# A change to a kernel

A Trainium2 kernel in raw Bass. Each change is traced through the code before it is run; then its result is given, and at the end why.

## The inputs

From the reference program:

~~~python
D_MODEL = 1024
BATCH = 1
SEQ = 1024
DEPTH = 1
DEC_BATCH = 8
DEC_SEQ = 4
PAST_LEN = 256
PAGE_SIZE = 128
MIX_WIDTH = D_MODEL
ATTN_WIDTH = MIX_WIDTH // 2
REC_WIDTH = MIX_WIDTH - ATTN_WIDTH
A_HEADS = 4
A_HD = ATTN_WIDTH // (2 * A_HEADS)
A_VD = 2 * A_HD
R_HEADS = 4
R_DK = REC_WIDTH // R_HEADS
R_DV = REC_WIDTH // R_HEADS
REC_CHUNK = 64
N_BUCKETS = 32
MAX_DISTANCE = 128
D_FF = ((8 * D_MODEL // 3 + 127) // 128) * 128
CONV_W = 3
Q_BLOCK = 128
EPS = 1e-6
IN_COLS = 3 * ATTN_WIDTH + 4 * REC_WIDTH
SPLITS = [ATTN_WIDTH, 2 * ATTN_WIDTH, 3 * ATTN_WIDTH,
          3 * ATTN_WIDTH + REC_WIDTH, 3 * ATTN_WIDTH + 2 * REC_WIDTH, 3 * ATTN_WIDTH + 3 * REC_WIDTH]
kernel_name = 'hymba_diffattn_hgrn2_convglu_step'
_drawn_inputs = setup_inputs
def setup_inputs(seed: int = 0) -> dict:
    key = jax.random.key(seed)
    ks = jax.random.split(key, 24)
    n_pages = PAST_LEN // PAGE_SIZE
    used = DEC_BATCH * n_pages
    n_phys = used + max(1, used // 4)
    nrm = lambda k, s, sc: jax.random.normal(k, s, jnp.float32) * sc
    page_table = jax.random.permutation(ks[0], n_phys)[:used].reshape(DEC_BATCH, n_pages).astype(jnp.int32)
    return {
        'x_prompt': nrm(ks[1], (BATCH, SEQ, D_MODEL), 1.0),
        'x_sample': nrm(ks[2], (DEC_BATCH, DEC_SEQ, D_MODEL), 1.0),
        'cache_k': nrm(ks[3], (DEPTH, n_phys, PAGE_SIZE, A_HEADS, 2, A_HD), 1.0),
        'cache_v': nrm(ks[4], (DEPTH, n_phys, PAGE_SIZE, A_HEADS, A_VD), 1.0),
        'page_table': page_table,
        'state_hgrn': nrm(ks[5], (DEPTH, DEC_BATCH, R_HEADS, R_DK, R_DV), 0.3),
        'state_conv': nrm(ks[6], (DEPTH, DEC_BATCH, CONV_W - 1, D_FF), 1.0),
        'rel_bias': nrm(ks[7], (N_BUCKETS, A_HEADS), 0.5),
        'norm1_g': 1.0 + nrm(ks[8], (DEPTH, D_MODEL), 0.02),
        'w_in': nrm(ks[9], (DEPTH, D_MODEL, IN_COLS), D_MODEL ** -0.5),
        'qk_norm_g': 1.0 + nrm(ks[10], (DEPTH, 2, 2, A_HD), 0.02),
        'lambda_qk': nrm(ks[11], (DEPTH, 4, A_HD), 0.1),
        'subln_g': 1.0 + nrm(ks[12], (DEPTH, A_VD), 0.02),
        'hgrn_lb': nrm(ks[13], (DEPTH + 1, REC_WIDTH), 0.1),
        'hgrn_onorm_g': 1.0 + nrm(ks[14], (DEPTH, R_DV), 0.02),
        'w_out': nrm(ks[15], (DEPTH, MIX_WIDTH, D_MODEL), MIX_WIDTH ** -0.5),
        'norm2_g': 1.0 + nrm(ks[16], (DEPTH, D_MODEL), 0.02),
        'w_gate': nrm(ks[17], (DEPTH, D_MODEL, D_FF), D_MODEL ** -0.5),
        'w_up': nrm(ks[18], (DEPTH, D_MODEL, D_FF), D_MODEL ** -0.5),
        'conv_w': nrm(ks[19], (DEPTH, CONV_W, D_FF), CONV_W ** -0.5),
        'conv_b': nrm(ks[20], (DEPTH, D_FF), 0.01),
        'w_down': nrm(ks[21], (DEPTH, D_FF, D_MODEL), D_FF ** -0.5),
    }
def setup_inputs(seed=0):
    import zlib
    import numpy as np
    out = dict(_drawn_inputs(seed))
    spreads = {}
    factors = {'qk_norm_g': 2.815,
     'subln_g': 5.941,
     'hgrn_onorm_g': 7.491,
     'norm2_g': 2.835,
     'conv_b': 8.0}
    for name, (base, spread) in spreads.items():
        noise = np.random.default_rng([zlib.crc32(name.encode()), seed]).standard_normal(out[name].shape)
        drawn = base * np.exp(spread * noise) if base else spread * noise
        out[name] = __import__('jax').numpy.asarray(drawn.astype(out[name].dtype))
    for name, factor in factors.items():
        out[name] = (out[name] * factor).astype(out[name].dtype)
    return out
~~~

## The kernel

This version passes the check below. Parts that the changes do not touch are left out, as marked.

~~~python
import math
from contextlib import ExitStack
import numpy as np
import concourse.bass as bass
from concourse import mybir
F32 = mybir.dt.float32
F32R = mybir.dt.float32r
I32 = mybir.dt.int32
ALU = mybir.AluOpType
ACT = mybir.ActivationFunctionType
AX = mybir.AxisListType
P = 128
D = 1024
KC = D // P
# ... lines 15 to 17 left out
NS = NB * TS
TT = T + NS
NT = T // P
NPC = 3
PW = TT // NPC
H = 4
HD = 64
FW = H * P
PARTS = 7
# ... lines 27 to 36 left out
BW = 3 * P
NK = PAST + NS
W_SLOT = [0, 1, 0, 1, 0, 1, 2]
W_USES = [3, 3, 1]
W_NTH = [0, 0, 1, 1, 2, 2, 0]
W_BACK = [3, 3, 2, 2, 2, 2, 7]
# ... lines 43 to 49 stand in the diff
def piece(n):
    return slice(n * PW, (n + 1) * PW)
class Chain:
    def __init__(self, sem):
        self.sem, self.n = sem, 0
    def of(self, eng):
        self.eng = eng
        return self
    def __call__(self, ins):
        ins.then_inc(self.sem, 1)
        self.n = self.n + 1
        self.eng.wait_ge(self.sem, self.n)
    def loop(self, count, per):
        return _ChainLoop(self, count, per)
# ... lines 64 to 78 left out
def open_memory(nc, ctx, sems):
    def sb(name, shape, dt=F32):
        return ctx.enter_context(nc.sbuf_tensor(name, shape, dt))
    def ps(name, shape):
        return ctx.enter_context(nc.psum_tensor(name, shape, F32))
    def sem(name):
        sems.append(nc.alloc_semaphore(name))
        return sems[-1]
    return sb, ps, sem
def clear_last(nc, keep):
# ... lines 89 to 95 stand in the diff
        dist = sb("dist", [33, BW])
        sdist = sb("sdist", [33, TS, NK])
        relrow = sb("relrow", [33, H, P])
        selrow = sb("selrow", [33, TS, P])
        smask = sb("smask", [P, 2, NK])
        skew = sb("skew_rows", [P, H, BW])
# ... lines 102 to 114 left out
        gsub = vector(keep, "subln_g")
        tables_in = sem("tables_in")
# ... lines 117 to 123 stand in the diff
        with nc.Block() as block:
            @block.sync
            def _(sp):
                sp.dma_start(rel[0:32, :], io["rel_bias"]).then_inc(tables_in, 16)
                sp.dma_start(dist[:, :], io["c_dist"]).then_inc(tables_in, 16)
                sp.dma_start(sdist[:, :, :], io["c_sdist"]).then_inc(tables_in, 16)
# ... lines 130 to 154 stand in the diff
                v = nc.vector
                v.memset(keep["ones"][:, :], 1.0)
                v.memset(keep["eps"][:, :], EPS)
                v.memset(selrow[:, :, :], 0.0)
                link(v.memset(rel[32:33, :], MASKED))
                dve.wait_ge(tables_in, 16 * TABLES)
                v.tensor_copy(relrow[:, :, :], rel[:, :].rearrange("p (h o) -> p h o", o=1).broadcast_to([33, H, P])).then_inc(rel_ready, 1)
                for t in range(TS):
                    for b in range(4):
                        out = selrow[:, t, 32 * b:32 * b + 32].rearrange("p (h m t) -> p h m t", h=H, m=2)[:, :, :, t]
                        src = rel[:, :].rearrange("p (h o) -> p h o", o=1).broadcast_to([33, H, 2])
# ... lines 166 to 193 left out
            def _(act):
                act.wait_ge(exp_wanted, 1)
                nc.scalar.activation(lexp[:, :], lsum[:, :], ACT.Exp).then_inc(exp_ready, 1)
                act.wait_ge(exp_wanted, 2)
                nc.scalar.activation(lbe[:, :, :], lbr[:, :, :], ACT.Exp).then_inc(exp_ready, 1)
            @block.tensor
            def _(pe):
                pe.wait_ge(tables_in, 16 * TABLES)
                nc.tensor.transpose(pvec[:, 0:NVEC], vrows[:, :], keep["ident"][0:NVEC, 0:NVEC]).then_inc(bias_ready, 1)
                pe.wait_ge(rel_ready, 1)
                for h in range(H):
                    nc.tensor.matmul(pb[:, h, 0:BW], relrow[:, h, :], dist[:, :], start=True, stop=True).then_inc(bias_ready, 1)
                pe.wait_ge(rel_ready, 1 + 4 * TS)
                for t in range(TS):
                    last = nc.tensor.matmul(psb[:, 0:NK], selrow[:, t, :], sdist[:, t, :], start=(t == 0), stop=(t == TS - 1))
                last.then_inc(bias_ready, 1)
# ... lines 210 to 217 left out
        last = nc.tensor.matmul(out, wlo[:, k, :], hi[:, k, :], start=False, stop=(k == chunks - 1))
    return last
def norm_squares(nc, act, src, sq, sq_ready, sq_used):
    for k in range(KC):
        if k >= 2:
            act.wait_ge(sq_used, k - 1)
        nc.scalar.activation(sq[:, k % 2, :], src[:, k, :], ACT.Square).then_inc(sq_ready, 1)
def norm_sums(nc, pe, ones, sq, ms, sq_ready, sq_used, ms_ready):
    for k in range(KC):
        pe.wait_ge(sq_ready, k + 1)
        for n in range(NPC):
            last = nc.tensor.matmul(ms[n][:, 0:PW], ones[:, :], sq[:, k % 2, piece(n)], start=(k == 0), stop=(k == KC - 1))
            if k == KC - 1:
                last.then_inc(ms_ready, 1)
        if k < KC - 1:
            last.then_inc(sq_used, 1)
def norm_inverse(nc, act, eps, ms, rb, ms_ready, rb_ready, link):
    for n in range(NPC):
        act.wait_ge(ms_ready, n + 1)
        last = nc.scalar.activation(rb[:, piece(n)], ms[n][:, 0:PW], ACT.Ln, bias=eps[:, 0:1], scale=1.0 / D)
    link(last)
    for n in range(NPC):
        nc.scalar.activation(rb[:, piece(n)], rb[:, piece(n)], ACT.Exp, scale=-0.5).then_inc(rb_ready, 1)
# ... lines 241 to 246 left out
def norm_low(nc, dve, src, gain, rb, hf, hh, hl, rb_ready, hf_ready, hi_ready, lo_ready):
    steps = [(n, k) for n in range(NPC) for k in range(KC)]
    def low(j):
        n, k = steps[j]
        dve.wait_ge(hi_ready, j + 1)
        nc.vector.tensor_tensor(hl[:, k, piece(n)], hf[:, j % NPC, :], hh[:, k, piece(n)].bitcast(F32), ALU.subtract).then_inc(lo_ready, 1)
    for j, (n, k) in enumerate(steps):
        if k == 0:
            dve.wait_ge(rb_ready, n + 1)
        if j >= NPC:
            dve.wait_ge(lo_ready, j - NPC + 1)
        nc.vector.scalar_tensor_tensor(hf[:, j % NPC, :], src[:, k, piece(n)], gain[:, k:k + 1], rb[:, piece(n)], ALU.mult, ALU.mult)\
          .then_inc(hf_ready, 1)
# ... lines 260 to 266 stand in the diff
        hh = sb("h_hi", [P, KC, TT], F32R)
        hl = sb("h_lo", [P, KC, TT], F32R)
# ... lines 269 to 279 stand in the diff
        KDT = rest[:, 0:(NT + 1) * P].rearrange("p (t c) -> p t c", c=P)
        ends = rest[:, (NT + 1) * P:(NT + 1) * P + NT + NB]
# ... lines 282 to 293 stand in the diff
        lo_ready = sem("lo_ready")
        raw_in = [sem(f"raw_in{s}") for s in range(3)]
# ... lines 296 to 299 left out
        qk_rb = sem("qk_rb")
# ... lines 301 to 315 left out
        w_view = io["w_in"][0].rearrange("(k p) (t h c) -> p t k h c", p=P, t=PARTS, h=H)
        W0, Z0, F0, R0, N0 = PARTS, NPC * PARTS, NPC, 1, 2 * NPC
# ... lines 318 to 329 left out
        with nc.Block() as block:
            @block.sync
            def _(sp):
                for s, n in ((w_ready, W0), (z_ready, Z0), (z_free, F0), (tr_free[0], R0), (tr_free[1], R0), (qk_normed, N0), (qk_rb, N0)):
                    sp.sem_inc(s, n)
# ... lines 335 to 346 stand in the diff
                with sp.Fori(0, H) as h:
                    def load(c):
                        sp.wait_ge(w_ready, split_at(h, c) - (W_BACK[c] - 1))
                        sp.dma_start(raw[:, W_SLOT[c], :, :], w_view[:, c, :, bass.ds(h, 1), :].rearrange("p k o c -> p k (o c)"))\
                          .then_inc(raw_in[W_SLOT[c]], 16)
                    def store(name, src, ready, value):
                        sp.wait_ge(ready, value)
                        sp.dma_start(io[name + "_d"][bass.ds(h, 1)].rearrange("o p t -> p (o t)"), src[:, :]).then_inc(stored[name], 16)
# ... lines 355 to 366 left out
                    store("k", ZK, qk_normed, normed(h, 1))
                    load(5)
                    store_tokens("kt", io["k_prompt"], io["k_sample"], 0)
                    store("rq", ZRQ, z_free, copied(h, 3, NPC - 1))
                    store_tokens("v", io["v_prompt"], io["v_sample"], 1)
                    load(6)
# ... lines 373 to 378 stand in the diff
                with link.loop(H, PARTS) as h:
                    for c in range(PARTS):
                        s = W_SLOT[c]
                        pool.wait_ge(raw_in[s], h * (16 * W_USES[s]) + 16 * (W_NTH[c] + 1))
                        pool.wait_ge(z_ready, h * (NPC * PARTS) + (Z0 + NPC * (c - W_BACK[c] + 1)))
                        split_weights(nc, keep["ones"][:, :], raw[:, s, :, :], whi[s][:, :, :], wlo[s][:, :, :], link).then_inc(w_ready, 1)
            @block.tensor
# ... lines 386 to 399 stand in the diff
                        if n == 0:
                            pe.wait_ge(w_ready, split_at(h, c) + 1)
# ... lines 402 to 404 left out
                        split_product(nc, zp[n][:, 0:PW], whi[s], wlo[s], hh[:, :, piece(n)], hl[:, :, piece(n)]).then_inc(z_ready, 1)
# ... lines 406 to 410 left out
                            nc.tensor.matmul(ms[n][:, 0:PW], keep["blk"][:, :], sq[:, i, piece(n)], start=True, stop=True).then_inc(qk_ms, 1)
                    def tokens(i, src, ready, value):
                        pe.wait_ge(ready, value)
                        for b, first, end, use in ((0, 0, 4, 2 * i), (1, 4, 8, i), (0, 8, 9, 2 * i + 1)):
                            pe.wait_ge(tr_free[b], h * TR_PER[b] + (use + R0))
                            for t in range(first, end):
                                rows = P if t < NT else NS
                                last = nc.tensor.transpose(tr[b][0:rows, (t - first) * P:(t - first + 1) * P], src[:, t * P:t * P + rows], keep["ident"][:, :])
# ... lines 419 to 423 left out
                    tokens(1, ZV, z_free, copied(h, 2, NPC - 1)), main(3, 2)
                    main(4, 0), main(4, 1), main(4, 2)
                    main(5, 0), main(5, 1), main(5, 2)
                    main(6, 0), tokens(2, ZRI, z_free, copied(h, 5, NPC - 1)), main(6, 1), tokens(3, KD, kd_ready, h + 1), main(6, 2)
            @block.scalar
# ... lines 429 to 444 stand in the diff
                        act.wait_ge(z_ready, summed(h, c, n))
                        return a(dst[:, piece(n)], zp[n][:, 0:PW], func)
                    def squared(c, n, dst):
                        copy(c, n, dst)
# ... lines 449 to 458 stand in the diff
                    free("k")
                    squared(1, 0, ZK)
                    inverse(0)
                    squared(1, 1, ZK), squared(1, 2, ZK)
                    free("v")
                    copy(2, 0, ZV).then_inc(z_free, 1)
# ... lines 465 to 489 left out
                    for name, src in (("ri", tm[:, 2]), ("kd", KDT)):
                        if name == "kd":
                            act.wait_ge(tr_free[0], token_major(h, 3))
                        act.dma_start(io[name + "_d"][bass.ds(h, 1)].rearrange("o p t c -> p (o t) c")[:, 0:NT, :], src[:, 0:NT, :]).then_inc(stored[name], 16)
                        act.dma_start(io[name + "_d"][bass.ds(h, 1)].rearrange("o p t c -> p (o t) c")[0:NS, NT, :], src[0:NS, NT, :]).then_inc(stored[name], 16)
                    act.dma_start(io["ends_d"][bass.ds(h, 1)].rearrange("o p t -> p (o t)"), ends).then_inc(stored["kd"], 16)
                    act.wait_ge(z_free, copied(h, 6, NPC - 1))
                    act.dma_start(io["rg_d"][bass.ds(h, 1)].rearrange("o p t -> p (o t)"), ZRG[:, :]).then_inc(stored["rg"], 16)
                for n in ("kk", "b", "qd", "kd", "ri", "rg"):
                    act.wait_ge(stored[n], STORES[n] * (H + 1))
# ... lines 500 to 509 stand in the diff
                dve.wait_ge(lo_ready, KC * NPC)
                with dve.Fori(0, H) as h:
                    def scale(i, z):
                        for n in range(NPC):
                            dve.wait_ge(qk_rb, h * (2 * NPC) + (N0 + NPC * i + n + 1))
                            v.scalar_tensor_tensor(z[:, piece(n)], z[:, piece(n)], vector(keep, "qk_norm_g")[:, i:i + 1], rb[:, i, piece(n)],
                                                   ALU.mult, ALU.mult).then_inc(qk_normed, 1)
                    def tokens(i, name, dst):
                        dve.wait_ge(stored[name], h * STORES[name] + STORES[name])
                        for b, first, end, use in ((0, 0, 4, 2 * i), (1, 4, 8, i), (0, 8, 9, 2 * i + 1)):
                            dve.wait_ge(tr_ready[b], h * TR_PER[b] + (use + 1))
                            rows = P if first < NT else NS
# ... lines 522 to 535 left out
                            last = v.tensor_tensor_scan(B[:, t:t + w], keep["ones"][:, 0:w], LF[:, t:t + w], 0.0, ALU.mult, ALU.add)
# ... lines 537 to 568 left out
        sb, ps, sem = open_memory(nc, ctx, keep["sems"])
# ... lines 570 to 649 left out
                def load(h):
                    p = h % 2
                    for ready, copies in ((early_in, ((Q[p][0:HD, 0, :], io["q_d"][h, 0:HD, 0:T]), (Q[p][HD:P, 1, :], io["q_d"][h, HD:P, 0:T]), (K[p][:, :], io["k_d"][h, :, 0:T]),
                                                      (B[p][:, :], io["b_d"][h]), (KK[p][:, :], io["kk_d"][h]), (RQ[p][:, :], io["rq_d"][h]))),
                                          (loaded, ((V[p][:, :, :], io["v_prompt"].rearrange("(t p) h c -> h p t c", p=P)[h]),
                                                    (KDT[p][:, 0:NT, :], io["kd_d"][h, :, 0:NT, :]), (KDT[p][0:NS, NT, :], io["kd_d"][h, 0:NS, NT, :]),
                                                    (RI[p][:, 0:NT, :], io["ri_d"][h, :, 0:NT, :]), (RI[p][0:NS, NT, :], io["ri_d"][h, 0:NS, NT, :]),
                                                    (QD[p][:, :], io["qd_d"][h]), (ends[p][:, :], io["ends_d"][h])))):
                        for dst, src in copies:
                            sp.dma_start(dst, src).then_inc(ready[p], 16)
# ... lines 660 to 739 left out
                                last = nc.tensor.transpose(trp[:, (j % 4) * P:(j % 4 + 1) * P], A[i % 2][:, j * P:(j + 1) * P], keep["ident"][:, :])
# ... lines 741 to 869 left out
                    def link(ins):
                        ins.then_inc(small, 1)
                        count[0] += 1
                        dve.wait_ge(small, h * SMALL + count[0])
# ... lines 874 to 973 left out
def samples(nc, io, keep, O, hh, hl, acc):
    with ExitStack() as ctx:
        sb, ps, sem = open_memory(nc, ctx, keep["sems"])
        pt = sb("pt", [1, 2 * NB], I32)
        flat = acc[:, :, :].rearrange("p k t -> p (k t)")
        pages = [flat[:, 2 * FW * i:2 * FW * (i + 1)].rearrange("p (g c) -> p g c", g=2) for i in range(6)]
        kp, vp = pages[0:2], pages[2:6]
# ... lines 981 to 986 stand in the diff
        QS = sb("QS", [P, H, NS])
        QZ = sb("QZ", [P, NB, H, 32])
# ... lines 989 to 1002 left out
        ms = opv + [ps("o_ms", [P, 512])]
# ... lines 1004 to 1007 left out
        o_in = [sem(f"o_in{j}") for j in range(H)]
        rg_in = [sem(f"rg_in{p}") for p in range(2)]
        sq_ready = sem("o_sq_ready")
        ms_ready = sem("o_ms_ready")
        ln_ready = sem("o_ln_ready")
        rb_ready = sem("o_rb_ready")
        on_ready = sem("on_ready")
        hi_ready = sem("o_hi_ready")
        o_clear = sem("o_clear")
# ... lines 1017 to 1029 left out
        with nc.Block() as block:
            @block.sync
            def _(sp):
# ... lines 1033 to 1044 left out
                for s in range(NB):
                    if 4 <= s < 6:
                        sp.wait_ge(tr_ready, 2 * (s + 2) + 2)
                    if s >= 6:
                        sp.wait_ge(pv_ready, s - 5)
                    for g in range(2):
# ... lines 1051 to 1056 stand in the diff
                def sums(j):
                    pe.wait_ge(sq_ready, j + 1)
                    for n in range(NPC):
                        if j:
                            pe.wait_ge(ln_ready, (j - 1) * NPC + n + 1)
                        mm(ms[n][:, 0:PW], keep["ones"][:, :], sq[:, j % 2, piece(n)], start=True, stop=True).then_inc(ms_ready, 1)
                for s in range(NB):
# ... lines 1064 to 1068 left out
                            last = nc.tensor.transpose(trs[g][:, h * P:(h + 1) * P], kp[s % 2][:, g, h * P:(h + 1) * P], keep["ident"][:, :])
# ... lines 1070 to 1075 left out
                    rows = slice(32 * (s % 4), 32 * (s % 4) + 32)
# ... lines 1077 to 1088 left out
                    nc.tensor.transpose(ptp[:, 0:P], sc[:, g, 0:P], keep["ident"][:, :])
                    nc.tensor.transpose(ptp[:, P:2 * P], sc[:, g, P:2 * P], keep["ident"][:, :])
                    nc.tensor.transpose(ptp[0:NS, 2 * P:3 * P], sc[:, g, PAST:NK], keep["ident"][:, :]).then_inc(pt_ready, 1)
                for g in range(2):
# ... lines 1093 to 1095 left out
                    for s in range(4 * g, 4 * g + 4):
                        pe.wait_ge(v_in[s], 32)
                        rows = slice(32 * (s % 4), 32 * (s % 4) + 32)
# ... lines 1099 to 1104 left out
                        last = nc.tensor.transpose(trs[g][:, h * P:(h + 1) * P], OV[:, g, h * P:(h + 1) * P], keep["ident"][:, :])
                    last.then_inc(ot_ready, 1)
            @block.scalar
            def _(act):
                a = nc.scalar.activation
                def keys(s):
                    act.wait_ge(tr_ready, 2 * s + 2)
# ... lines 1112 to 1122 stand in the diff
                    for n in range(NPC):
                        act.wait_ge(ms_ready, j * NPC + n + 1)
                        a(rb[:, j % 2, piece(n)], ms[n][:, 0:PW], ACT.Ln, bias=keep["eps"][:, 0:1], scale=1.0 / P).then_inc(ln_ready, 1)
# ... lines 1126 to 1161 stand in the diff
                for h in range(H):
                    for m in range(2):
                        rows, col = slice(m * HD, (m + 1) * HD), 8 * h + 4 * m
                        last = v.tensor_copy(QZ[rows, :, h, col:col + TS], QS[rows, h, :].rearrange("p (b t) -> p b t", t=TS))
                last.then_inc(qz_ready, 1)
                def keys(s):
                    dve.wait_ge(tr_ready, 2 * s + 1)
                    if s >= 2:
                        dve.wait_ge(sg_ready, s - 1)
                    v.tensor_copy(KT[s % 2][:, :, 0:P], trs[0][:, :].rearrange("p (h c) -> p h c", h=H)).then_inc(tr_free[0], 1)
                link(v.tensor_scalar(sfac[:, 0:1], keep["rowsel"][:, 1:2], keep["lam"][:, 1:2], None, ALU.mult))
                link(v.tensor_tensor(sfac[:, 0:1], sfac[:, 0:1], keep["rowsel"][:, 0:1], ALU.add))
# ... lines 1174 to 1221 left out
def mix(nc, io, keep, O, hh, hl, acc, total):
    with ExitStack() as ctx:
        sb, ps, sem = open_memory(nc, ctx, keep["sems"])
        raw = sb("m_raw", [P, 2, KC, P])
        whi = [sb(f"m_whi{s}", [P, KC, P], F32R) for s in range(2)]
        wlo = [sb(f"m_wlo{s}", [P, KC, P], F32R) for s in range(2)]
        sq = sb("m_sq", [P, TT])
        rb = sb("m_rb", [P, H, NS])
        zp = [ps(f"m_ps{n}", [P, 512]) for n in range(2 * NPC)]
        ms = ps("m_ms", [P, 512])
        x_back = sem("x_back")
        raw_in = [sem(f"m_raw_in{s}") for s in range(2)]
# ... lines 1234 to 1236 left out
        sq_ready = sem("m_sq_ready")
        ms_ready = sem("m_ms_ready")
        rb_ready = sem("m_rb_ready")
        on_ready = sem("m_on_ready")
        hi_ready = sem("m_hi_ready")
# ... lines 1242 to 1244 left out
        w_view = io["w_out"][0].rearrange("(k p) (d c) -> d p k c", p=P, c=P)
        new = slice(T, TT)
        clear_last(nc, keep)
        with nc.Block() as block:
            @block.sync
# ... lines 1250 to 1259 stand in the diff
                with link.loop(KC // 2, 2) as pair:
                    for s in range(2):
                        pool.wait_ge(raw_in[s], pair * 16 + 16)
                        pool.wait_ge(z_ready, pair * (2 * NPC) + NPC * (s + 1))
                        split_weights(nc, keep["ones"][:, :], raw[:, s, :, :], whi[s][:, :, :], wlo[s][:, :, :], link).then_inc(w_ready, 1)
            @block.tensor
            def _(pe):
                pe.wait_ge(sq_ready, 1)
                nc.tensor.matmul(ms[:, 0:H * NS], keep["ones"][:, :], sq[:, 0:H * NS], start=True, stop=True).then_inc(ms_ready, 1)
                with pe.Fori(0, KC // 2) as pair:
                    for s in range(2):
                        pe.wait_ge(w_ready, pair * 2 + (s + 3))
                        for n in range(NPC):
                            if n == NPC - 1:
                                pe.wait_ge(lo_ready, 1)
                            pe.wait_ge(z_free, pair * (2 * NPC) + (NPC * s + n + 1))
                            split_product(nc, zp[NPC * s + n][:, 0:PW], whi[s], wlo[s], hh[:, :, piece(n)], hl[:, :, piece(n)]).then_inc(z_ready, 1)
# ... lines 1277 to 1283 stand in the diff
                link(a(rb[:, :, :], ms[:, 0:H * NS].rearrange("p (h t) -> p h t", h=H), ACT.Ln, bias=keep["eps"][:, 0:1], scale=1.0 / P))
                a(rb[:, :, :], rb[:, :, :], ACT.Exp, scale=-0.5).then_inc(rb_ready, 1)
                act.wait_ge(on_ready, 1)
                a(hh[:, 0:H, new], O[:, 0:H, new], ACT.Copy).then_inc(hi_ready, 1)
                with act.Fori(0, KC) as d:
# ... lines 1289 to 1292 left out
            def _(dve):
# ... lines 1294 to 1313 left out
def mlp(nc, io, keep, acc, total):
    with ExitStack() as ctx:
        sb, ps, sem = open_memory(nc, ctx, keep["sems"])
        hh = sb("f_hi", [P, KC, TT], F32R)
        hl = sb("f_lo", [P, KC, TT], F32R)
        raw = sb("f_raw", [P, 3, KC, P])
# ... lines 1320 to 1328 left out
        rb = total
# ... lines 1330 to 1335 left out
        ms_ready, rb_ready = sem("f_ms_ready"), sem("f_rb_ready")
        hf_ready, hi_ready, lo_ready = sem("f_hf_ready"), sem("f_hi_ready"), sem("f_lo_ready")
        raw_in = [sem(f"f_raw_in{s}") for s in range(3)]
# ... lines 1339 to 1368 left out
            def _(sp):
                for s, n in ((w_ready, W0), (dn_free[0], 1), (dn_free[1], 1), (g_free, NPC), (u_free, NPC), (g_ready, 2 * NPC),
                             (u_ready, 2 * NPC), (conv_stored, 32), (al_ready, 2), (c_ready, 1), (s_ready, 1), (gs_ready, 1), (g18_ready, 1)):
                    sp.sem_inc(s, n)
                sp.wait_ge(scr_clear, 1)
                with sp.Fori(0, GROUPS) as g:
                    for k, (n, view) in enumerate(zip(names, (g_view, u_view, g_view, u_view, d_view, d_view))):
                        c = g * G2 + (k // 2 if k < 4 else k - 4)
                        sp.wait_ge(w_ready, g * 6 + (k + W0 - 2))
                        sp.dma_start(raw[:, k % 3, :, :], part(view, c)).then_inc(raw_in[k % 3], 16)
                        if k in (0, 2):
                            sp.wait_ge(gs_ready, g * 2 + (k // 2 + 1))
                            sp.dma_start(scr[0:2 * NB, :], rows(s_view, c)).then_inc(scr_in, 16)
            @block.gpsimd
            def _(pool):
                link = keep["pool_chain"].of(pool)
                nc.gpsimd.memset(scr[:, :], 0.0).then_inc(scr_clear, 1)
                with link.loop(GROUPS, 6) as g:
                    for k, n in enumerate(names):
                        pool.wait_ge(raw_in[k % 3], g * 32 + 16 * (k // 3 + 1))
                        if n[0] == "g":
                            pool.wait_ge(g_ready, g * (2 * NPC) + NPC * (k // 2 + 1))
                        elif n[0] == "u":
                            pool.wait_ge(u_ready, g * (2 * NPC) + NPC * (k // 2 + 1))
                        elif n == "d0":
                            pool.wait_ge(g_ready, g * (2 * NPC) + (2 * NPC + NPC + 1))
                        split_weights(nc, keep["ones"][:, :], raw[:, k % 3, :, :], whi[n][:, :, :], wlo[n][:, :, :], link).then_inc(w_ready, 1)
# ... lines 1396 to 1398 left out
                    nc.tensor.matmul(gp[n][:, 0:PW], keep["ones"][:, :], total[:, piece(n)], start=True, stop=True).then_inc(ms_ready, 1)
# ... lines 1400 to 1413 left out
                        nc.tensor.transpose(dn[0][:, 0:P], scr[:, :], keep["ident"][:, :]).then_inc(dn_ready[0], 1)
# ... lines 1415 to 1418 left out
                        nc.tensor.transpose(dn[1][0:2 + 2 * NB, 0:P], g18[:, :], keep["ident"][:, :]).then_inc(dn_ready[1], 1)
# ... lines 1420 to 1455 left out
                            last = nc.tensor.transpose(gp[b][0:w, j * P:(j + 1) * P], acc[:, 4 * b + j, t * P:t * P + w], keep["ident"][:, :])
# ... lines 1457 to 1491 left out
                    def high(c):
                        act.wait_ge(u_free, g * (2 * NPC) + (NPC * c + 2 * NPC))
                        if c == 0 and not first:
                            act.wait_ge(g_ready, g * (2 * NPC) + (2 * NPC + NPC + 1))
                        a(ahi[c][:, :], prod, ACT.Copy).then_inc(ah_ready, 1)
# ... lines 1497 to 1589 left out
    half = np.arange(P) // HD
# ... lines 1591 to 1625 left out
def program(nc, arrays, upto=9):
    io = {}
    for name, a in arrays.items():
        io[name] = nc.dram_tensor(name, a.shape, mybir.dt.from_np(a.dtype), kind="ExternalInput").ap()
    for name, shape in OUTPUTS:
        io[name] = nc.dram_tensor(name, shape, F32, kind="ExternalOutput").ap()
    for name, shape in SCRATCH:
        io[name] = nc.dram_tensor(name, shape, F32, kind="Internal").ap()
    with ExitStack() as ctx:
        sb, ps, sem = open_memory(nc, ctx, [])
        keep = {n: sb(n, shape, dt) for n, shape, dt in (
            ("ident", [P, P], F32), ("blk", [P, P], F32), ("ones", [P, P], F32), ("eps", [P, 1], F32),
            ("lmask", [P, P + (LEVELS - 1) * P // 2], I32), ("slmask", [NS, SLEVELS, NS], I32), ("rowmask", [NS, NB], F32), ("rowsel", [P, 2], F32), ("bias", [P, H, 2 * P], F32), ("far", [P, H], F32),
            ("sbias", [P, 2, NK], F32), ("lam", [P, 2], F32), ("lb0", [P, H], F32), ("lb1", [P, H], F32),
# ... lines 1640 to 1649 stand in the diff
        total = sb("total", [P, TT])
        with ExitStack() as outputs:
            O = outputs.enter_context(nc.sbuf_tensor("O", [P, 2 * H, TT], F32))
            hh = outputs.enter_context(nc.sbuf_tensor("o_hi", [P, 2 * H, TT], F32R))
            hl = outputs.enter_context(nc.sbuf_tensor("o_lo", [P, 2 * H, TT], F32R))
# ... lines 1655 to 1669 left out
~~~

## The check

Each version is built for the chip and then run in the instruction-level simulator with its race detector on. The run must end, and the outputs must be finite and agree with the reference within bounds. A version can fail by a data race, a semaphore race, a deadlock, NaN or inf, wrong values, a read of memory that it has not written, or a refusal by the build. The simulator fills memory that was never written with NaN and refuses most reads of bytes that still belong to an earlier tile.

## Change 1, to the kernel above

~~~diff
--- before.py
+++ after.py
@@ -43,7 +43,7 @@
 VECTORS = {"norm1_g": (0, KC), "norm2_g": (8, KC), "conv_w": (16, 3 * FC), "conv_b": (82, FC), "qk_norm_g": (104, 2),
            "subln_g": (106, 1), "hgrn_onorm_g": (107, 1), "hgrn_lb": (108, 2 * H)}
 NVEC = 116
-TABLES = 19
+TABLES = 14
 def vector(keep, name):
     first, rows = VECTORS[name]
     return keep["vec"][:, first:first + rows]
@@ -89,7 +89,9 @@
     if keep["last"]:
         nc.clear_and_free_semaphores(keep["last"])
     keep["last"], keep["sems"] = keep["sems"], []
-def prepare(nc, io, keep):
+def x_tile(io, t):
+    return (io["x_prompt"][0, t * P:(t + 1) * P, :], P) if t < NT else (io["x_sample"].rearrange("b t d -> (b t) d"), NS)
+def prepare(nc, io, keep, x):
     with ExitStack() as ctx:
         sb, ps, sem = open_memory(nc, ctx, keep["sems"])
         rel = sb("rel", [33, H])
@@ -117,7 +119,6 @@
         rel_ready = sem("rel_ready")
         bias_ready = sem("bias_ready")
         skew_ready = sem("skew_ready")
-        skewed = sem("skewed")
         exp_ready = sem("exp_ready")
         exp_wanted = sem("exp_wanted")
         clear_last(nc, keep)
@@ -130,25 +131,23 @@
                 sp.dma_start(smask[:, :, :], io["c_smask"]).then_inc(tables_in, 16)
                 sp.dma_start(lq[:, :, :], io["lambda_qk"].broadcast_to([P, 4, HD])).then_inc(tables_in, 16)
                 sp.dma_start(keep["ident"][:, :], io["c_ident"]).then_inc(tables_in, 16)
-                sp.dma_start(keep["blk"][:, :], io["c_blk"]).then_inc(tables_in, 16)
-                sp.dma_start(keep["lmask"][:, :], io["c_lmask"]).then_inc(tables_in, 16)
-                sp.dma_start(keep["slmask"][:, :, :], io["c_slmask"]).then_inc(tables_in, 16)
-                sp.dma_start(keep["rowmask"][:, :], io["c_rowmask"]).then_inc(tables_in, 16)
-                sp.dma_start(keep["rowsel"][:, :], io["c_rowsel"]).then_inc(tables_in, 16)
                 for name, view in (("norm1_g", "o (k p) -> (o k) p"), ("norm2_g", "o (k p) -> (o k) p"), ("conv_w", "o j (c p) -> (o j c) p"),
                                    ("conv_b", "o (c p) -> (o c) p"), ("qk_norm_g", "o a m d -> (o a) (m d)"), ("subln_g", "o p -> o p"),
                                    ("hgrn_onorm_g", "o p -> o p"), ("hgrn_lb", "a (h p) -> (a h) p")):
                     first, rows = VECTORS[name]
                     src = io[name] if view == "o p -> o p" else io[name].rearrange(view, **({"p": P} if "(k p)" in view or "(c p)" in view or "(h p)" in view else {}))
                     sp.dma_start(vrows[first:first + rows, :], src).then_inc(tables_in, 16)
+                for t in range(NT + 1):
+                    src, rows = x_tile(io, t)
+                    sp.dma_start(x[t][0:rows, :], src).then_inc(keep["x_in"][t // 3], 16)
+                sp.dma_start(keep["blk"][:, :], io["c_blk"]).then_inc(keep["late_in"], 16)
+                sp.dma_start(keep["lmask"][:, :], io["c_lmask"]).then_inc(keep["late_in"], 16)
+                sp.dma_start(keep["slmask"][:, :, :], io["c_slmask"]).then_inc(keep["late_in"], 16)
+                sp.dma_start(keep["rowmask"][:, :], io["c_rowmask"]).then_inc(keep["late_in"], 16)
+                sp.dma_start(keep["rowsel"][:, :], io["c_rowsel"]).then_inc(keep["late_in"], 16)
                 sp.wait_ge(skew_ready, H)
-                sp.dma_start(io["skew"].rearrange("h p w -> p h w"), skew[:, :, :]).then_inc(skewed, 16)
-                sp.wait_ge(skewed, 16)
-                for h in range(H):
-                    flat = io["skew"][h].rearrange("p w -> (p w)")
-                    shifted = flat[P - 1:P - 1 + P * (BW - 1)].rearrange("(p w) -> p w", w=BW - 1)
-                    sp.dma_start(keep["bias"][:, h, :], shifted[:, 0:2 * P]).then_inc(skewed, 16)
-                sp.wait_ge(skewed, 16 * (H + 1))
+                sp.dma_start(io["skew"].rearrange("h p w -> p h w"), skew[:, :, :]).then_inc(keep["skewed"], 16)
+                sp.wait_ge(keep["skewed"], 16)
             @block.vector
             def _(dve):
                 link = keep["dve_chain"].of(dve)
@@ -260,7 +259,7 @@
         if j:
             low(j - 1)
     low(len(steps) - 1)
-def project(nc, io, keep):
+def project(nc, io, keep, x, z_room, tm):
     with ExitStack() as ctx:
         sb, ps, sem = open_memory(nc, ctx, keep["sems"])
         xT = sb("xT", [P, KC, TT])
@@ -269,11 +268,10 @@
         raw = sb("w_raw", [P, 3, KC, P])
         whi = [sb(f"w_hi{s}", [P, KC, P], F32R) for s in range(3)]
         wlo = [sb(f"w_lo{s}", [P, KC, P], F32R) for s in range(3)]
-        ZQ, ZK, ZV, ZRQ, ZRF, ZRI, ZRG = [sb(f"z_{n}", [P, TT]) for n in ("q", "k", "v", "rq", "rf", "ri", "rg")]
-        tm = sb("tm", [P, 3, NT + 1, P])
+        ZQ, ZK, ZV, ZRQ, ZRF, ZRI, ZRG = [z_room[:, c, :] for c in range(PARTS)]
         sq = sb("sq", [P, 2, TT])
         rb = sb("rb", [P, 2, TT])
-        lnb = sb("lnb", [P, PW])
+        rx = sb("rx", [P, NT + 1])
         hf = rb[:, 1, :].rearrange("p (s w) -> p s w", s=NPC)
         KK, LF, B, EB, KD, QD = [xT[:, k, :] for k in range(6)]
         rest = xT[:, 6:8, :].rearrange("p k t -> p (k t)")
@@ -282,12 +280,12 @@
         zp = [ps(f"z_ps{n}", [P, 512]) for n in range(NPC)]
         ms = [ps(f"ms_ps{n}", [P, 512]) for n in range(NPC)]
         tr = [ps(f"tr_ps{n}", [P, 512]) for n in range(2)]
-        x_in = [sem(f"x_in{s}") for s in range(3)]
+        x_in = keep["x_in"]
         x_tr = [sem(f"x_tr{b}") for b in range(2)]
         x_ev = [sem(f"x_ev{b}") for b in range(2)]
-        sq_ready = sem("sq_ready")
         ms_ready = sem("ms_ready")
-        sq_used = sem("sq_used")
+        rx_ready = sem("rx_ready")
+        rx_clear = sem("rx_clear")
         rb_ready = sem("rb_ready")
         hf_ready = sem("hf_ready")
         hi_ready = sem("hi_ready")
@@ -335,12 +333,10 @@
                 for n in NAMES:
                     sp.sem_inc(stored[n], STORES[n])
                 sp.sem_inc(qd_ready, 1)
-                for t in range(NT + 1):
-                    rows = P if t < NT else NS
-                    if t >= 3:
-                        sp.wait_ge(x_tr[1], t - 2)
-                    src = io["x_prompt"][0, t * P:(t + 1) * P, :] if t < NT else io["x_sample"].rearrange("b t d -> (b t) d")
-                    sp.dma_start(tm[0:rows, t % 3, 0:KC, :].rearrange("p k c -> p (k c)"), src).then_inc(x_in[t % 3], 16)
+                for h in range(H):
+                    flat = io["skew"][h].rearrange("p w -> (p w)")
+                    shifted = flat[P - 1:P - 1 + P * (BW - 1)].rearrange("(p w) -> p w", w=BW - 1)
+                    sp.dma_start(keep["bias"][:, h, :], shifted[:, 0:2 * P]).then_inc(keep["skewed"], 16)
                 sp.wait_ge(x_ev[0], NT + 1)
                 sp.wait_ge(x_ev[1], NT + 1)
                 sp.dma_start(io["x_d"], xT[:, :, :]).then_inc(x_stored, 16)
@@ -373,6 +369,7 @@
                 for n in ("q", "k", "kt", "v", "rq"):
                     sp.wait_ge(stored[n], STORES[n] * (H + 1))
                 sp.wait_ge(x_stored, 16)
+                sp.wait_ge(keep["skewed"], 16 * (H + 1))
             @block.gpsimd
             def _(pool):
                 link = keep["pool_chain"].of(pool)
@@ -386,14 +383,21 @@
             def _(pe):
                 for t in range(NT + 1):
                     rows = P if t < NT else NS
-                    pe.wait_ge(x_in[t % 3], 16 * (t // 3 + 1))
+                    pe.wait_ge(x_in[t // 3], 48)
                     for half in range(2):
                         if t:
                             pe.wait_ge(x_ev[half], t)
                         for j in range(4):
-                            last = nc.tensor.transpose(tr[half][:, j * P:j * P + rows], tm[0:rows, t % 3, half * 4 + j, :], keep["ident"][0:rows, 0:rows])
+                            last = nc.tensor.transpose(tr[half][:, j * P:j * P + rows], x[t][0:rows, (half * 4 + j) * P:(half * 4 + j + 1) * P], keep["ident"][0:rows, 0:rows])
                         last.then_inc(x_tr[half], 1)
-                norm_sums(nc, pe, keep["ones"], sq, ms, sq_ready, sq_used, ms_ready)
+                pe.wait_ge(rx_ready, 1)
+                for t in range(NT + 1):
+                    rows = P if t < NT else NS
+                    last = nc.tensor.matmul(ms[t // 4][:, (t % 4) * P:(t % 4) * P + rows], rx[0:rows, t:t + 1].broadcast_to([rows, P]), keep["ident"][0:rows, 0:rows],
+                                            start=True, stop=True)
+                    if t in (3, 7, 8):
+                        last.then_inc(ms_ready, 1)
+                pe.wait_ge(keep["late_in"], 5 * 16)
                 with pe.Fori(0, H) as h:
                     def main(c, n):
                         s = W_SLOT[c]
@@ -429,16 +433,18 @@
             def _(act):
                 a = nc.scalar.activation
                 link = keep["act_chain"].of(act)
+                act.wait_ge(rx_clear, 1)
                 for t in range(NT + 1):
                     rows = P if t < NT else NS
-                    act.wait_ge(x_tr[1], t + 1)
-                    a(xT[:, 4:8, t * P:t * P + rows], tr[1][:, :].rearrange("p (k c) -> p k c", k=4)[:, :, 0:rows], ACT.Copy).then_inc(x_ev[1], 1)
-                act.wait_ge(x_ev[0], NT + 1)
-                act.wait_ge(x_ev[1], NT + 1)
-                norm_squares(nc, act, xT, sq, sq_ready, sq_used)
-                norm_inverse(nc, act, keep["eps"], ms, rb[:, 0, :], ms_ready, rb_ready, link)
+                    act.wait_ge(x_in[t // 3], 48)
+                    link(a(sq[0:rows, 0, 0:D], x[t][0:rows, :], ACT.Square, accum_out=rx[0:rows, t:t + 1]))
+                link(a(rx[:, :], rx[:, :], ACT.Ln, bias=keep["eps"][:, 0:1], scale=1.0 / D))
+                a(rx[:, :], rx[:, :], ACT.Exp, scale=-0.5).then_inc(rx_ready, 1)
+                for n, w in enumerate((512, 512, NS)):
+                    act.wait_ge(ms_ready, n + 1)
+                    a(rb[:, 0, 512 * n:512 * n + w], ms[n][:, 0:w], ACT.Copy).then_inc(rb_ready, 1)
                 norm_high(nc, act, hf, hh, hf_ready, hi_ready)
-                with link.loop(H, 2 * NPC) as h:
+                with link.loop(H, 2) as h:
                     def free(name):
                         act.wait_ge(stored[name], h * STORES[name] + STORES[name])
                     def copy(c, n, dst, func=ACT.Copy):
@@ -449,10 +455,11 @@
                         a(sq[:, c, piece(n)], zp[n][:, 0:PW], ACT.Square).then_inc(z_free, 1)
                     def inverse(i):
                         for n in range(NPC):
-                            act.wait_ge(qk_rb, h * (2 * NPC) + (N0 + NPC * i + n))
                             act.wait_ge(qk_ms, h * (2 * NPC) + (NPC * i + n + 1))
-                            link(a(lnb[:, :], ms[n][:, 0:PW], ACT.Ln, bias=keep["eps"][:, 0:1], scale=1.0 / HD))
-                            a(rb[:, i, piece(n)], lnb[:, :], ACT.Exp, scale=-0.5).then_inc(qk_rb, 1)
+                            last = a(rb[:, i, piece(n)], ms[n][:, 0:PW], ACT.Ln, bias=keep["eps"][:, 0:1], scale=1.0 / HD)
+                        link(last)
+                        for n in range(NPC):
+                            a(rb[:, i, piece(n)], rb[:, i, piece(n)], ACT.Exp, scale=-0.5).then_inc(qk_rb, 1)
                     free("q")
                     for n in range(NPC):
                         squared(0, n, ZQ)
@@ -500,10 +507,12 @@
             @block.vector
             def _(dve):
                 v = nc.vector
+                v.memset(rx[:, :], 1.0).then_inc(rx_clear, 1)
                 for t in range(NT + 1):
                     rows = P if t < NT else NS
-                    dve.wait_ge(x_tr[0], t + 1)
-                    v.tensor_copy(xT[:, 0:4, t * P:t * P + rows], tr[0][:, :].rearrange("p (k c) -> p k c", k=4)[:, :, 0:rows]).then_inc(x_ev[0], 1)
+                    for b in range(2):
+                        dve.wait_ge(x_tr[b], t + 1)
+                        v.tensor_copy(xT[:, 4 * b:4 * b + 4, t * P:t * P + rows], tr[b][:, :].rearrange("p (k c) -> p k c", k=4)[:, :, 0:rows]).then_inc(x_ev[b], 1)
                 dve.wait_ge(x_ev[1], NT + 1)
                 norm_low(nc, dve, xT, vector(keep, "norm1_g"), rb[:, 0, :], hf, hh, hl, rb_ready, hf_ready, hi_ready, lo_ready)
                 dve.wait_ge(x_stored, 16)
@@ -981,6 +990,7 @@
         rb = flat[:, 12 * FW:12 * FW + 2 * TT].rearrange("p (j t) -> p j t", j=2)
         V_ROOM = [vp[0], vp[1], vp[2], vp[3], kp[0], kp[1], vp[0], vp[1]]
         sq = sb("o_sq", [P, 2, TT])
+        row_of_ones = sb("row_of_ones", [P, TT])
         rg = sb("o_rg", [P, 2, TT])
         KT = [sb(f"KT{p}", [P, H, PAST]) for p in range(2)]
         KN = sb("KN", [P, H, NS])
@@ -1051,6 +1061,23 @@
                         page = sp.value_load(pt[0:1, 2 * s + g:2 * s + g + 1], min_val=0, max_val=io["cache_v"].shape[1] - 1)
                         sp.dma_start(V_ROOM[s][:, g, :], io["cache_v"][0].rearrange("n p h c -> n p (h c)")[bass.ds(page, 1)].rearrange("o p c -> p (o c)"))\
                           .then_inc(v_in[s], 16)
+            @block.gpsimd
+            def _(pool):
+                tt = nc.gpsimd.tensor_tensor
+                def square(j):
+                    pool.wait_ge(o_in[j // 2], 16)
+                    if j >= 2:
+                        pool.wait_ge(ms_ready, NPC * (j - 1))
+                    tt(sq[:, j % 2, :], O[:, j, :], O[:, j, :], ALU.mult).then_inc(sq_ready, 1)
+                def high(j):
+                    pool.wait_ge(on_ready, j + 1)
+                    tt(hh[:, j, :], O[:, j, :], row_of_ones[:, :], ALU.mult).then_inc(hi_ready, 1)
+                pool.wait_ge(o_clear, 2)
+                square(0), square(1)
+                for j in range(0, 2 * H, 2):
+                    if j + 2 < 2 * H:
+                        square(j + 2), square(j + 3)
+                    high(j), high(j + 1)
             @block.tensor
             def _(pe):
                 mm = nc.tensor.matmul
@@ -1112,11 +1139,6 @@
                     if s >= 2:
                         act.wait_ge(sg_ready, s - 1)
                     a(KT[s % 2][:, :, P:2 * P], trs[1][:, :].rearrange("p (h c) -> p h c", h=H), ACT.Copy).then_inc(tr_free[1], 1)
-                def square(j):
-                    act.wait_ge(o_in[j // 2], 16)
-                    if j >= 2:
-                        act.wait_ge(ms_ready, NPC * (j - 1))
-                    a(sq[:, j % 2, :], O[:, j, :], ACT.Square).then_inc(sq_ready, 1)
                 def log(j):
                     if j >= 2:
                         act.wait_ge(on_ready, j - 1)
@@ -1126,36 +1148,32 @@
                 def inverse(j):
                     act.wait_ge(ln_ready, NPC * (j + 1))
                     a(rb[:, j % 2, :], rb[:, j % 2, :], ACT.Exp, scale=-0.5).then_inc(rb_ready, 1)
-                def high(j):
-                    act.wait_ge(on_ready, j + 1)
-                    a(hh[:, j, :], O[:, j, :], ACT.Copy).then_inc(hi_ready, 1)
-                def load_gate(i):
-                    act.dma_start(rg[:, i % 2, :], io["rg_d"][i]).then_inc(rg_in[i % 2], 16)
-                for j in range(H):
+                def load_outputs(j):
                     n = T if 2 * j < H else TT
                     act.dma_start(O[:, 2 * j:2 * j + 2, 0:n], io["o_d"][2 * j:2 * j + 2].rearrange("h p t -> p h t")[:, :, 0:n]).then_inc(o_in[j], 16)
-                load_gate(0), load_gate(1)
-                act.wait_ge(o_clear, 1)
-                keys(0), square(0)
-                keys(1), square(1)
+                def load_gate(i):
+                    if i >= 2:
+                        act.wait_ge(on_ready, H + i - 1)
+                    act.dma_start(rg[:, i % 2, :], io["rg_d"][i]).then_inc(rg_in[i % 2], 16)
+                load_outputs(0)
+                keys(0)
+                load_outputs(1)
+                keys(1)
+                load_outputs(2), load_outputs(3), load_gate(0), load_gate(1)
                 for s in range(2, NB, 2):
-                    j = s - 2
                     keys(s)
-                    log(j), square(j + 2), log(j + 1), square(j + 3), inverse(j), inverse(j + 1)
+                    log(s - 2), log(s - 1), inverse(s - 2), inverse(s - 1)
                     keys(s + 1)
-                    for i in (j, j + 1):
-                        high(i)
-                        if H <= i:
-                            load_gate(i - H + 2)
+                load_gate(2), load_gate(3)
                 log(2 * H - 2), log(2 * H - 1), inverse(2 * H - 2), inverse(2 * H - 1)
                 for g in range(2):
                     act.wait_ge(smx_ready, g + 1)
                     a(sc[:, g, :], sc[:, g, :], ACT.Exp, bias=snm[:, g:g + 1], accum_out=ssum[:, g:g + 1]).then_inc(sx_ready, 1)
-                high(2 * H - 2), high(2 * H - 1)
             @block.vector
             def _(dve):
                 v = nc.vector
                 link = keep["dve_chain"].of(dve)
+                v.memset(row_of_ones[:, :], 1.0).then_inc(o_clear, 1)
                 v.memset(O[:, 0:H, T:TT], 0.0).then_inc(o_clear, 1)
                 link(v.memset(QZ[:, :, :, :], 0.0))
                 dve.wait_ge(news_in, 48)
@@ -1250,10 +1268,15 @@
             def _(sp):
                 for s, n in ((w_ready, 2), (z_ready, 2 * NPC), (z_free, 2 * NPC)):
                     sp.sem_inc(s, n)
-                with sp.Fori(0, KC // 2) as pair:
+                def load(d, s):
+                    sp.dma_start(raw[:, s, :, :], w_view[d].rearrange("o p k c -> p (o k) c")).then_inc(raw_in[s], 16)
+                load(slice(0, 1), 0)
+                load(slice(1, 2), 1)
+                sp.dma_start(acc[:, :, :], io["x_d"]).then_inc(x_back, 16)
+                with sp.Fori(1, KC // 2) as pair:
                     for s in range(2):
                         sp.wait_ge(w_ready, pair * 2 + (s + 1))
-                        sp.dma_start(raw[:, s, :, :], w_view[bass.ds(pair * 2 + s, 1)].rearrange("o p k c -> p (o k) c")).then_inc(raw_in[s], 16)
+                        load(bass.ds(pair * 2 + s, 1), s)
             @block.gpsimd
             def _(pool):
                 link = keep["pool_chain"].of(pool)
@@ -1277,7 +1300,6 @@
             @block.scalar
             def _(act):
                 a = nc.scalar.activation
-                act.dma_start(acc[:, :, :], io["x_d"]).then_inc(x_back, 16)
                 link = keep["act_chain"].of(act)
                 a(sq[:, 0:H * NS].rearrange("p (h t) -> p h t", h=H), O[:, 0:H, new], ACT.Square).then_inc(sq_ready, 1)
                 act.wait_ge(ms_ready, 1)
@@ -1640,10 +1662,18 @@
             ("vec", [P, NVEC], F32))}
         keep["sems"], keep["last"] = [], []
         for name in ("dve", "act", "pool"):
-            keep[f"{name}_chain"] = Chain(sem(f"{name}_done"))
-        prepare(nc, io, keep)
-        if upto >= 1:
-            project(nc, io, keep)
+            keep[f"{name}_chain"] = Chain(ctx.enter_context(nc.semaphore(f"{name}_done")))
+        keep["x_in"] = [ctx.enter_context(nc.semaphore(f"x_in{g}")) for g in range(3)]
+        keep["late_in"] = ctx.enter_context(nc.semaphore("late_in"))
+        keep["skewed"] = ctx.enter_context(nc.semaphore("skewed"))
+        with ExitStack() as first:
+            z_room = first.enter_context(nc.sbuf_tensor("z_room", [P, PARTS, TT], F32))
+            tm = first.enter_context(nc.sbuf_tensor("tm", [P, 3, NT + 1, P], F32))
+            flat = z_room[:, :, :].rearrange("p c t -> p (c t)")
+            x = [flat[:, t * D:(t + 1) * D] for t in range(NT - 1)]
+            x += [tm[:, t, 0:KC, :].rearrange("p k c -> p (k c)") for t in range(2)]
+            prepare(nc, io, keep, x)
+            project(nc, io, keep, x, z_room, tm)
         if upto >= 2:
             heads(nc, io, keep)
         acc = sb("residual", [P, KC, TT])
~~~

### Trace

1. The hunks, in order.
   - `TABLES` goes from 19 to 14.
   - `x_tile` is added, and `prepare` takes `x`. It loads nine x tiles under `x_in`, five constants under `late_in`, and stores the skew under `keep["skewed"]`.
   - `project`: Z tiles become `z_room` views, `tm` comes from outside, `lnb` goes and `rx` comes. The shifted bias loads move here.
   - `project` PE: transposes read `x[t]`; nine small matmuls into `ms` replace `norm_sums`; there is a wait on `late_in`.
   - `project` ACT: squares with `accum_out`, then Ln, Exp and copies; the link loop has 2 per trip; `inverse` works in place.
   - `project` DVE: it clears `rx` and evacuates both `tr` banks.
   - `samples`: `row_of_ones` is added, squares and highs move to GpSimd, and the O and gate loads are reordered.
   - `mix`: the first two weight loads are peeled, and the `acc` load moves to SP.
   - `program`: long-lived semaphores, and `z_room` and `tm` in an outer stack.

2. `TABLES`. The remaining increments are rel, dist, sdist, smask, lq and ident, which is 6, plus 8 vectors: 14. The five removed had made 19. Closed.

3. Room for x. Seven tiles of 1024 floats take 7168 of `z_room`'s 7 * 1056 = 7392. `x[7]` and `x[8]` are `tm[:, 0]` and `tm[:, 1]` over 8 contiguous chunks. In `project`, `lnb` (1408 bytes) goes and `rx` (36 bytes) comes; Z and `tm` keep their sizes, so it shrinks. `prepare` gains 43392 bytes beside small tables.

4. `x_in`. Tile t increments `x_in[t // 3]`, three tiles per group, and PE and ACT wait for 48. Could a partial count pass? 48 is the full total of the three DMAs, so all have landed. These semaphores come from the outer context and are not in `keep["sems"]`, so `clear_last` leaves them alone while DMAs fly.

5. `late_in`. Five DMAs make 80, and PE waits `5 * 16` before the head loop. `blk` is first read by PE after that; the masks are read in later blocks. Lines 166 to 193 of `prepare` are left out, so whether one reads a late table is not shown.

6. Skew. SP waits 16 in `prepare`, then issues four shifted loads in `project`. The final wait of `16 * (H + 1)` = 80 equals 16 + 64. Bias is read in `heads`, after this block. Closed.

7. Transposes. At t=0 PE fills `tr[0]` and `tr[1]`; at t=4 it waits `x_ev[half] >= 4`; at t=8 rows are 32. DVE increments each `x_ev[b]` once per tile, reaching 9. DVE then waits only on `x_ev[1]`. Is the last `xT[:, 0:4]` write ordered? It precedes the b=1 copy on a queue that the Trainium skill's PSUM page calls strict FIFO, and that later copy is waited for after its completion increment. Closed.

8. `rx`. DVE memsets [128, 9] to 1.0 and ACT waits `rx_clear`. Each square writes column t; column 8 writes rows 0 to 31, and the other rows keep 1.0, so the full Ln reads no NaN. The scratch `sq[.., 0, 0:D]` is 1024 of 1056 wide, and each write is linked. Ln is linked before Exp, and Exp signals `rx_ready`.

9. The broadcast matmul. Stationary [rows, 128] repeats `rx[k, t]`, moving is the identity: out[m, n] = rx[n, t]. That is the wanted row in every partition. t=0..3 fill bank `ms[0]`, 4..7 `ms[1]`, 8 `ms[2]` (32 columns). Does `start=True` four times in one bank hurt? The PSUM page says it clears bits, not data, and nothing accumulates. Increments after t=3, 7 and 8 give `ms_ready` 1, 2, 3, each before ACT reads that bank. The zero-step free dimension is an element step, and K is `rows` on both operands.

10. Copies against pieces. Copies cover 0-512, 512-1024 and 1024-1056. `norm_low` piece 0 (0-352) waits 1; piece 1 (352-704) waits 2; piece 2 (704-1056) waits 3. Every piece is covered.

11. Aliasing of x and Z. At h=0 ACT writes ZQ over `x[0]` after `z_ready`, which follows PE's transposes; ACT's own reads of x were each linked. `tm` is overwritten by DVE only after `tr_ready` of the head loop, which lies beyond `rx_ready`. Both ordered.

12. `inverse`. The removed `qk_rb` wait guarded `lnb`, which no longer exists. Ln now writes `rb[:, i, piece(n)]` earlier; might DVE still read the previous head's value? `free("q")` precedes `inverse(0)`, and that store waited on `qk_normed`; for k, `free("k")` stands earlier. At h=0 the third piece's `z_ready` required all of `lo_ready`, so the norm's reads of `rb` and `hf` are finished. The last Ln is linked before the Exps, and the earlier two precede it in FIFO. Link count: old 2 * 3, now one per `inverse`, so 2 per trip. The `ms` reuse wait of PE is among lines 406-410, left out; `qk_rb` still follows every Ln.

13. `samples`, GpSimd. Operands are SBUF only. Multiplying by ones into an F32R tile is a plain tensor_tensor. `o_clear >= 2` needs both the `row_of_ones` memset and the O memset. `square(j)` waits for the O load and, for j=2, 3 and 7, `ms_ready` 3, 6 and 18, meaning sums(j-2) has read the slot. `high(j)` waits `on_ready >= j+1`.

14. Deadlock? The Pool order is sq 0, 1, 2, 3, high 0, 1, sq 4, 5, high 2, 3 and so on to high 6, 7. The old ACT stream had the same order among these, entangled with keys and logs; separating them only removes edges. `square(3)` needs sums(1), which needs log(0), which does not sit behind a high.

15. Gates and loads. `load_gate(2)` waits `on_ready >= 5`: head 4, the last user of slot 0. `load_gate(3)` waits 6. Heads 4 and 5 use gates 0 and 1, and `log(5)` only needs `on_ready` 4, so no cycle. O loads for heads 0-3 end at T, disjoint from the memset. `row_of_ones` costs 4224 bytes; the `samples` total cannot be formed because tiles are left out.

16. `mix`. `w_ready` starts at 2 and the old pair 0 waited for 1 and 2, so unconditional first loads match. Pair 1 waits 3 and 4, each after a split. `raw_in` still gets one load per pair and slot. `acc` is loaded after the earlier block, under `x_back`.

17. Weighing. Every traced count, alias and bank ordering closes. The riskiest new access is ACT's write of `ZQ` over x tiles in `z_room`; `act.wait_ge(z_ready, summed(h, c, n))` with the linked squares closes it. What remains is unseen: space in `samples` and hidden readers in `prepare`. The forecast is a pass.

Verdict before the run: it passes the check (chance of passing: 84 in 100).

### Result

The version passed the check.

## Why change 1 passed

A near version read memory that it had not written, or went out of bounds:

~~~text
RuntimeError: Attempt to read data for sbuf tensor skew_rows (id: 29) accessed memory that's potentially conflicting with
  - xT (line 81, 
~~~

From that version to this one:

~~~diff
--- before.py
+++ after.py
@@ -148,4 +148,5 @@
                 sp.wait_ge(skew_ready, H)
                 sp.dma_start(io["skew"].rearrange("h p w -> p h w"), skew[:, :, :]).then_inc(keep["skewed"], 16)
+                sp.wait_ge(keep["skewed"], 16)
             @block.vector
             def _(dve):
@@ -333,5 +334,4 @@
                     sp.sem_inc(stored[n], STORES[n])
                 sp.sem_inc(qd_ready, 1)
-                sp.wait_ge(keep["skewed"], 16)
                 for h in range(H):
                     flat = io["skew"][h].rearrange("p w -> (p w)")
~~~

The fragile place is the skew store at the end of `prepare`. `sp.dma_start(io["skew"].rearrange("h p w -> p h w"), skew[:, :, :])` reads `skew_rows`, an SBUF tensor of `prepare`'s own `ExitStack`. When that stack closes, `project` allocates `xT`, and the message shows the two share bytes. The rule, from the code and the message: a DMA must have completed before an engine instruction writes another tensor that shares its source's bytes. `sp.wait_ge(keep["skewed"], 16)`, the last SP line in `prepare`'s block, does this. The DMA page of the Trainium skill supplies the count: only the full 16 means that all data has landed.

The near version had the same wait, but in `project`, after the `sem_inc` lines. There it still ordered the store before the shifted loads from `io["skew"]`, but held only SP. The other engines could start on `xT`; the writers are likely the DVE copies of the transposes, since the message names the tensor and not the instruction. The kernel before the change waited inside `prepare` for 16 and then for `16 * (H + 1)`. This change moves the four shifted loads to `project`. That is safe: they read DRAM and write `keep["bias"]`, and `project` waits for 80 at its end. The chip was not run.

The trace in hindsight. Step 6 decides the case only in part: it has "SP waits 16 in `prepare`" and follows the bias, but never says that this wait protects `skew_rows` from `xT`. Step 17 calls the `ZQ` write the riskiest; the near run points to the skew store. Step 14, "only removes edges", is false: `load_outputs(1)` now stands behind `keys(0)`, and `load_outputs(2)`, `load_outputs(3)` and both first gates behind `keys(1)`. These add edges, though no printed line closes a cycle. Step 7, and step 12 for the earlier two Lns, take completion order from a FIFO queue. Steps 5, 11 and 12 lean partly on left-out lines. The pass settles, for the simulator, the space in `samples` and hidden readers of the late tables.

To carry over. When a DMA's completion wait or its follow-up work moves into a later allocation scope, check that the DMA's SBUF source or destination outlives the wait, beyond checking that the data's consumer is ordered.
